# A change to a kernel

A Trainium2 kernel in Tile. Each change is traced through the code before it is run; then its result is given, and at the end why.

## The inputs

From the reference program:

~~~python
D_MODEL = 1024
BATCH = 1
SEQ = 512
DEPTH = 1
DILATED_GROUPS = ((128, 1), (512, 4), (2048, 16))
N_ATT_GROUPS = 3
ATT_HEADS_PER_GROUP = 4
ATT_HEAD_DIM = 128
ATT_WIDTH = N_ATT_GROUPS * ATT_HEADS_PER_GROUP * ATT_HEAD_DIM
ATT_OUT_WIDTH = ATT_HEADS_PER_GROUP * ATT_HEAD_DIM
ATT_Q_BLOCK = 128
ROPE_THETA = 500000.0
ROPE_DIMS = ATT_HEAD_DIM // 4
MLSTM_HEADS = 4
MLSTM_WIDTH = D_MODEL
MLSTM_HEAD_DIM = MLSTM_WIDTH // MLSTM_HEADS
MLSTM_CHUNK = 64
CONV_WIDTH = 4
D_FF = ((8 * D_MODEL // 3 + 127) // 128) * 128
RMS_EPS = 1e-6
COL_SIZES = (ATT_WIDTH, ATT_WIDTH, ATT_WIDTH, 2 * MLSTM_WIDTH, MLSTM_WIDTH, MLSTM_WIDTH,
             MLSTM_HEADS, MLSTM_HEADS, D_MODEL, D_MODEL)
IN_WIDTH = 3 * ATT_WIDTH + 4 * MLSTM_WIDTH + 2 * MLSTM_HEADS + 2 * D_MODEL
DEPTH_2 = 2
N_MIXERS = 2
N_HEADS = 16
HEAD_DIM = 64
N_KV_HEADS = 4
GROUP = N_HEADS // N_KV_HEADS
IDX_HEADS = 8
IDX_DIM = 64
TOPK_MAX = 256
Q_BLOCK = 128
ROPE_THETA_2 = 10000.0
CONV_WIDTH_2 = 3
def setup_inputs(seed=0):
    out = dict(first_inputs(seed))
    for name, value in second_inputs(seed + 1).items():
        if name != "x":
            out[name + "_2"] = value
    return out
def setup_inputs(seed=0):
    import zlib
    import numpy as np
    out = dict(_drawn_inputs(seed))
    spreads = {}
    factors = {'conv_b': 8.0,
     'mlstm_i_bias': 64.0,
     'ffn2_post_g': 3.201,
     'norm1_g_2': 6.359,
     'norm2_g_2': 8.0,
     'attn_q_norm_g_2': 8.0,
     'attn_k_norm_g_2': 8.0,
     'idx_k_ln_g_2': 8.0,
     'idx_k_ln_b_2': 8.0}
    for name, (base, spread) in spreads.items():
        noise = np.random.default_rng([zlib.crc32(name.encode()), seed]).standard_normal(out[name].shape)
        drawn = base * np.exp(spread * noise) if base else spread * noise
        out[name] = __import__('jax').numpy.asarray(drawn.astype(out[name].dtype))
    for name, factor in factors.items():
        out[name] = (out[name] * factor).astype(out[name].dtype)
    return out
~~~

## The kernel

This version passes the check below. Parts that the changes do not touch are left out, as marked.

~~~python
import math
from contextlib import ExitStack
import numpy as np
import concourse.bass as bass
import concourse.tile as tile
from concourse import mybir
from concourse._compat import with_exitstack
F32 = mybir.dt.float32
F32R = mybir.dt.float32r
BF = mybir.dt.bfloat16
I32 = mybir.dt.int32
AF = mybir.ActivationFunctionType
ALU = mybir.AluOpType
AX = mybir.AxisListType
P = 128
S = 512
D = 1024
ND = D // P
NT = S // P
DFF = 2816
EPS = 1e-6
NEG = -1e30
STAGES = ("ffn1", "mix", "ffn2", "dsa", "ffn3", "conv", "ffn4")
MIX_COLS = {}
# ... lines 25 to 29 left out
DSA_COLS = {"q": 0, "k": 1024, "v": 1280, "qi": 1536, "ki": 2048, "wi": 2112}
C_ID, C_INV, C_PERM, C_ZSEL, C_EXP, C_MASK, C_ROPC, C_ROPS, C_END = (
    0, 128, 130, 258, 458, 714, 1866, 2378, 2890)
C_KEEP = C_PERM
# ... lines 34 to 60 left out
class Weights:
    NRAW, NHL = 3, 4
    def __init__(self, nc, raw_pool, hl_pool, aside_pools, plan):
        self.nc, self.rp, self.hp, self.ap = nc, raw_pool, hl_pool, aside_pools
        self.units = []
        self.chunks = []
        for key, src, kt, cols, subs, aside in plan:
            self.chunks.append((src, kt, cols, len(self.units) + len(subs)))
            for s in subs:
                self.units.append((key, len(self.chunks) - 1, s, aside))
        self.raw = {}
        self.parts = {}
        self.n_load = self.n_split = self.n_take = self.n_done = self.n_ring = 0
        self.pool_lo = False
    def _load(self):
        src, kt, cols, _ = self.chunks[self.n_load]
        t = self.rp.tile([P, kt, cols], F32, tag="raw", name=f"raw{self.n_load}")
        self.nc.sync.dma_start(t, src)
        self.raw[self.n_load] = t
        self.n_load += 1
    def _loads(self):
        whole = 0
        if self.n_split < len(self.units):
            whole = self.units[self.n_split][1]
        else:
            whole = len(self.chunks)
        while self.n_load < min(len(self.chunks), whole + self.NRAW):
            self._load()
    def pump(self, most=None):
        nc = self.nc
        todo = len(self.units) if most is None else most
        while self.n_split < min(len(self.units), self.n_done + 2 * self.NHL) and todo:
# ... lines 93 to 100 left out
            hi, lo = (p.tile(shape, F32R, tag=t, name=f"{t}{self.n_split}") for p, t in pools)
# ... lines 102 to 108 left out
    def take(self, key):
        if self.n_split <= self.n_take:
            self.pump()
        assert self.units[self.n_take][0] == key, (self.units[self.n_take][0], key)
        got = self.parts.pop(self.n_take)
        self.n_take += 1
        return got
    def done(self):
        self.n_ring -= not self.units[self.n_done][3]
        self.n_done += 1
        self.pump()
def chunk_T(key, w, k0, kt, c0, cols, aside=False):
    src = w[k0 * P:(k0 + kt) * P, c0:c0 + cols].rearrange("(k p) c -> p k c", p=P)
    subs = [(0, kt, c, min(c + P, cols)) for c in range(0, cols, P)]
    return (key, src, kt, cols, subs, aside)
def chunk_N(key, w, k0, kt, c0, cols):
    src = w[k0 * P:(k0 + kt) * P, c0:c0 + cols].rearrange("(k p) c -> p k c", p=P)
    subs = [(k, k + 2, 0, cols) for k in range(0, kt, 2)]
    return (key, src, kt, cols, subs, False)
HALVES = ((0, 12), (12, 10))
def plan_out(key, w):
    plan = [chunk_T(key, w, 0, ND, c, 256) for c in range(0, D - 256, 256)]
    plan.append(chunk_T(key, w, 0, ND, D - 256, P))
    return plan + [chunk_T(key, w, k, ND // 2, D - P, P, True) for k in (0, ND // 2)]
# ... lines 133 to 146 left out
def plan_mix(A):
    w = A["w_in"][0]
    C = MIX_COLS
# ... lines 150 to 156 left out
    def qk(n):
        return [chunk_T("mix", w, 0, ND, C["qk"] + o + 256 * n, 256) for o in (0, 1024)]
# ... lines 159 to 171 left out
def plan_dsa(A):
    w = A["attn_w_in_2"][0]
    C = DSA_COLS
    plan = [chunk_T("dsa", w, 0, ND, C["ki"], 72)]
    plan += [chunk_T("dsa", w, 0, ND, C["qi"] + 256 * c, 256) for c in range(2)]
    plan.append(chunk_T("dsa", w, 0, ND, C["k"], 256))
    plan += [chunk_T("dsa", w, 0, ND, C["q"] + 256 * c, 256) for c in range(4)]
    plan.append(chunk_T("dsa", w, 0, ND, C["v"], 256))
    return plan + plan_out("dsa", A["attn_w_out_2"][0])
def plan_conv(A):
    w = A["conv_w_in_2"][0]
    plan = []
    for d in range(0, ND, 2):
        for n in (1, 2, 0):
            plan.append(chunk_T("conv", w, 0, ND, D * n + P * d, 256))
    return plan + plan_out("conv", A["conv_w_out_2"][0])
@with_exitstack
def body(ctx: ExitStack, tc: tile.TileContext, A: dict, consts: bass.AP, out: bass.AP,
# ... lines 190 to 193 left out
    cp = ctx.enter_context(tc.tile_pool(name="cst", bufs=1))
    bp = ctx.enter_context(tc.tile_pool(name="big", bufs=1))
    rawp = ctx.enter_context(tc.tile_pool(name="raw", bufs=Weights.NRAW))
    hlp = ctx.enter_context(tc.tile_pool(name="hl", bufs=Weights.NHL))
    tp = ctx.enter_context(tc.tile_pool(name="tmp", bufs=4))
    sp = ctx.enter_context(tc.tile_pool(name="side", bufs=2))
    sp1 = ctx.enter_context(tc.tile_pool(name="side1", bufs=2))
    cl = ctx.enter_context(tc.tile_pool(name="col", bufs=8))
    pmm = ctx.enter_context(tc.tile_pool(name="pmm", bufs=4, space=bass.MemoryType.PSUM))
    pbg = ctx.enter_context(tc.tile_pool(name="pbg", bufs=1, space=bass.MemoryType.PSUM))
    uniq = [0]
    def nm(s):
        uniq[0] += 1
        return f"{s}_{uniq[0]}"
    def big(tag, dt=F32, shape=(P, S)):
        return bp.tile(list(shape), dt, tag=tag, name=nm(tag))
    def tmp(shape=(P, S), dt=F32):
        return tp.tile(list(shape), dt, tag="t", name=nm("t"))
    def side(tag, shape, dt=F32):
        return sp.tile(list(shape), dt, tag=tag, name=nm(tag))
    def colt(shape=(P, 4)):
        return cl.tile(list(shape), F32, tag="col", name=nm("col"))
    def pm():
        return pmm.tile([P, S], F32, tag="mm", name=nm("mm"))
    def pb(tag):
        return pbg.tile([P, 1024], F32, tag=tag, name=nm(tag))
# ... lines 220 to 234 left out
    W = Weights(nc, rawp, hlp, (((sp, "ada_w"), (sp, "ada_w")), ((sp1, "wide"), (sp1, "wide"))), plan)
# ... lines 236 to 240 left out
    cst = cp.tile([P, C_KEEP], F32, tag="cst", name="cst")
    nc.scalar.dma_start(cst, consts[:, 0:C_KEEP])
    ident = cst[:, C_ID:C_ID + P]
    masks = cp.tile([P, 1152], BF, tag="masks", name="masks")
    nc.gpsimd.dma_start(masks, consts[:, C_MASK:C_MASK + 1152])
    dram = ctx.enter_context(tc.tile_pool(name="dram", bufs=1, space=bass.MemoryType.DRAM))
    inv_col, sgn_col = cst[:, C_INV:C_INV + 1], cst[:, C_INV + 1:C_INV + 2]
    W.pump()
    ones = cp.tile([P, P], F32, tag="ones", name="ones")
    nc.vector.memset(ones, 1.0)
    mhalf = cp.tile([P, 4], F32, tag="mhalf", name="mhalf")
    nc.vector.memset(mhalf, -0.5)
    rowsA = tmp((P, P))
    at = 0
# ... lines 255 to 264 left out
    assert at == P
    rowsB = tmp((P, P))
    nc.vector.memset(rowsB, 0.0)
    nc.scalar.dma_start(rowsB[0:64, :], A["conv_w"][0].rearrange("l (r p) -> (l r) p", p=P))
# ... lines 269 to 272 left out
    gb = cp.tile([P, 1], F32, tag="gb", name="gb")
# ... lines 274 to 276 left out
    cA = cp.tile([P, P], F32, tag="cA", name="cA")
    cB = cp.tile([P, P], F32, tag="cB", name="cB")
    for rows, cols in ((rowsA, cA), (rowsB, cB)):
        ps = pm()
        nc.tensor.transpose(ps[:, :P], rows, ident)
        nc.vector.tensor_copy(cols, ps[:, :P])
    def gcol(n, d, n_cols=1):
        c = colA[n] + d
        return cA[:, c:c + n_cols]
    half_post = {}
    for n in ("ffn1_post_g", "ffn2_post_g"):
        half_post[n] = cp.tile([P, ND], F32, tag="h" + n, name="h" + n)
        nc.vector.tensor_scalar(half_post[n], gcol(n, 0, ND), 0.5, None, op0=ALU.mult)
    X = [big(f"X{d}") for d in range(ND)]
    table = [None]
    def act(o, i, f, **kw):
        want = "nle" if f in (AF.Exp, AF.Ln) else "silu" if f == AF.Silu else "sig" if f == AF.Sigmoid else "sin" if f == AF.Sin else None
        if want is not None and want != table[0]:
            if want == "nle":
                nc.scalar.preload_act_table_set("natural_log_exp_and_others")
            table[0] = want
        nc.scalar.activation(o, i, f, **kw)
    csilu = cp.tile([P, ND], F32, tag="csilu", name="csilu")
    act(csilu, cB[:, 64:72], AF.Silu)
    class Sums:
        def __init__(self):
            self.acc = self.r = None
            self.n = [0, 0]
            self.rest = {}
            self.work = {}
        def square(self, t, h=None):
            c = cols_of(h)
            if self.n[h or 0] == 0:
                self.acc = self.acc or side("acc", (P, S))
                sq = self.acc
            else:
                sq = side("sq", (P, S))
            nc.scalar.activation(sq[:, c], t[:, c], AF.Square)
            for i in (0, 1) if h is None else (h,):
                self.n[i] += 1
            return sq
        def add(self, t, final, eng=None, h=None, sq=None):
            c = cols_of(h)
            sq = sq or self.square(t, h)
            if final:
                self.rest[h] = sq
            elif sq is not self.acc:
                (eng or nc.vector).tensor_tensor(self.acc[:, c], self.acc[:, c], sq[:, c], op=ALU.add)
        def gather(self, h=None):
            ps = pb("B" if h else "A")
            blocks = range(NT) if h is None else range(2 * h, 2 * h + 2)
            rest = {j: self.rest.get(j // 2, self.rest.get(None)) for j in blocks}
            todo = [(j, self.acc, rest[j] is None) for j in blocks]
            todo += [(j, rest[j], True) for j in blocks if rest[j] is not None]
            for i, (j, t, stop) in enumerate(todo):
                nc.tensor.matmul(ps[:, P * j:P * (j + 1)], t[:, P * j:P * (j + 1)], ones, start=i == 0,
                                 stop=stop, skip_group_check=True)
            v, y = colt(), colt()
            c = slice(blocks[0], blocks[-1] + 1)
            nc.vector.tensor_scalar(v[:, c], ps[:, P * blocks[0]:P * blocks[-1] + 1:P], 1.0 / D, EPS,
                                    op0=ALU.mult, op1=ALU.add)
            nc.gpsimd.tensor_tensor(y[:, c], v[:, c], mhalf[:, c], op=ALU.pow)
            self.work[h] = ps, blocks, c, v, y
        def root(self, h=None):
            _, _, c, v, y = self.work[h]
            z = colt()
            self.r = self.r or colt()
            nc.vector.tensor_tensor(z[:, c], y[:, c], y[:, c], op=ALU.mult)
            nc.vector.scalar_tensor_tensor(z[:, c], v[:, c], -0.5, z[:, c], op0=ALU.mult, op1=ALU.mult)
            nc.vector.scalar_tensor_tensor(self.r[:, c], z[:, c], 1.5, y[:, c], op0=ALU.add, op1=ALU.mult)
        def columns(self):
            self.gather()
            self.root()
        def spread(self, h=None):
            ps, blocks = self.work[h][:2]
            for j in blocks:
                nc.tensor.matmul(ps[:, S + P * j:S + P * (j + 1)], self.r[:, j:j + 1].to_broadcast([P, P]),
                                 ident, start=True, stop=True)
            return ps[:, S:2 * S]
    def cols_of(h):
        return slice(0, S) if h is None else slice(256 * h, 256 * h + 256)
    def mm3(ps, whi, wlo, hhi, hlo, start, stop):
        nc.tensor.matmul(ps, whi, hhi, start=start, stop=False)
        nc.tensor.matmul(ps, whi, hlo, start=False, stop=False)
        nc.tensor.matmul(ps, wlo, hhi, start=False, stop=stop)
    side_work = []
    slow_work = []
    deferred = []
    def step():
        todo, deferred[:] = deferred[:], []
        for f in todo:
            f()
        if side_work:
            try:
                next(side_work[0])
            except StopIteration:
                side_work.pop(0)
    def slow_step():
        if slow_work:
            try:
                next(slow_work[0])
            except StopIteration:
                slow_work.pop(0)
    def finish_side():
        while side_work or deferred:
            step()
    def one_T(key, rhs, m=P):
        hi, lo = W.take(key)
        ps = pm()
        n = len(rhs)
        for k in range(n):
            mm3(ps[:m], hi[:, k, :], lo[:, k, :], rhs[k][0], rhs[k][1], k == 0, k == n - 1)
        return ps
    beside = []
    def proj_T(key, n, rhs, evac, group=0, m=P, late=None, got=None, end=None):
        K = len(rhs)
        if group:
            parts = [W.take(key) for _ in range(group)]
            pss = [pm() for _ in range(group)]
            def products(c, ks, h):
                (hi, lo), ps, t = parts[c], pss[c], cols_of(h)
                for k in ks:
                    mm3(ps[:hi.shape[2], t], hi[:, k, :], lo[:, k, :], rhs[k][0][:, t], rhs[k][1][:, t],
                        k == 0, k == K - 1)
            cut = K - 3
            for k in range(K):
                t = cols_of(0)
                for w, x in ((0, 0), (1, 0), (0, 1)):
                    for c in range(group):
                        wt, ps = parts[c][w], pss[c]
                        nc.tensor.matmul(ps[:wt.shape[2], t], wt[:, k, :], rhs[k][x][:, t],
                                         start=k == 0 and w + x == 0, stop=k == K - 1 and x == 1)
                if beside:
                    beside.pop(0)()
            for k in range(cut):
                for c in range(group):
                    products(c, [k], 1)
            for c, ps in enumerate(pss):
                products(c, range(cut, K), 1)
                step()
                if late is None:
                    evac(c, ps)
                else:
                    if c == 0:
                        late.columns()
                    if c == group - 2:
                        got(late.spread())
                        for b in range(c):
                            evac(b, pss[b])
                    if c >= group - 2:
                        evac(c, ps)
                W.done()
        for c in range(group, n):
            if end and c == n - 1:
                two = [W.take(key), W.take(key)]
                def products(ps, ks, h):
                    t = cols_of(h)
                    for k in ks:
                        (hi, lo), kk = two[k // (K // 2)], k % (K // 2)
                        mm3(ps[:, t], hi[:, kk, :], lo[:, kk, :], rhs[k][0][:, t], rhs[k][1][:, t], k == 0, k == K - 1)
                last_in_halves(products, K, lambda ps, h: evac(c, ps, h), end)
                W.done()
                W.done()
                break
            ps = one_T(key, rhs, m)
            step()
            evac(c, ps)
            W.done()
            slow_step()
    def last_in_halves(products, K, evac, sums):
        p0, p1 = pm(), pm()
        products(p0, range(K), 0)
        evac(p0, 0)
        products(p1, range(K // 2), 1)
        sums().gather(0)
        products(p1, range(K // 2, K), 1)
        sums().root(0)
        evac(p1, 1)
    def in_halves(sums, make, between=None):
        todo = between or [lambda: sums.gather(1), lambda: sums.root(1)]
        Rs = big("R")
        for _ in half_maker(sums, make, 0, Rs):
            if todo:
                todo.pop(0)()
        beside.append(lambda: [None for _ in half_maker(sums, make, 1, Rs)])
    def half_maker(sums, make, h, Rs):
        R = sums.spread(h)
# ... lines 464 to 467 left out
        for d in range(ND):
# ... lines 469 to 473 left out
            if d == ND - 1:
                next(made[d], None)
            yield
    def proj_N(key, kt, lhs, evac, mids=()):
        pss = [pm() for _ in range(NT)]
        for k0 in range(0, kt, 2):
            hi, lo = W.take(key)
# ... lines 481 to 483 left out
            for k, j in order:
                ahi, alo = lhs(k, j)
                s, e = k == 0, k == kt - 1
                nc.tensor.matmul(pss[j], ahi, hi[:, k - k0, :], start=s, stop=False)
                nc.tensor.matmul(pss[j], ahi, lo[:, k - k0, :], start=False, stop=False)
                nc.tensor.matmul(pss[j], alo, hi[:, k - k0, :], start=False, stop=e)
                if e and j < len(mids) and mids[j]:
                    mids[j]()
            step()
            if k0 + 2 < kt:
                W.done()
        for j in range(NT):
            evac(j, pss[j])
        W.done()
    def split(hi, lo, src):
        nc.scalar.copy(hi, src)
        nc.vector.tensor_tensor(lo, src, hi.bitcast(F32), op=ALU.subtract)
    def h_tiles():
        return [(big(f"H{d}", F32R), big(f"L{d}", F32R)) for d in range(ND)]
    xs = [None]
    def x_square(d, h=None):
        if d == 0 and not h:
            xs[0] = Sums()
        return xs[0].square(X[d], h)
    def x_done(d, h=None, soon=True, sq=None):
        sq = sq or x_square(d, h)
        xs[0].add(X[d], d == ND - 1 and (soon or h == 1), nc.gpsimd if d < 5 or h is not None else nc.vector, h, sq)
    def gain_only(n):
        H = h_tiles()
        def make(d, h=None):
            hi, lo = H[d]
            g, t = gcol(n, d), cols_of(h)
            nc.scalar.activation(hi[:, t], X[d][:, t], AF.Copy, scale=g)
            return lambda: nc.vector.scalar_tensor_tensor(lo[:, t], X[d][:, t], g, hi.bitcast(F32)[:, t],
                                                          op0=ALU.mult, op1=ALU.subtract)
        return H, make
    def to_sbuf(ps, tag):
        t = big(tag)
        nc.scalar.copy(t, ps)
        return t
    left_over = []
    def times_norm(out, a, d, t, R, Rs):
        if d % 2:
            nc.gpsimd.tensor_tensor(out, a, Rs[:, t], op=ALU.mult)
        else:
            nc.vector.tensor_tensor(out, a, R[:, t], op=ALU.mult)
    def normed(gains, shift):
        H = h_tiles()
        def make(d, h, R, Rs):
            t = cols_of(h)
            hi, lo = H[d]
            xr = tmp()[:, t]
            times_norm(xr, X[d][:, t], d, t, R, Rs)
            yield
            nc.vector.tensor_scalar(xr, xr, gains(d), shift(d), op0=ALU.mult, op1=ALU.add)
            nc.scalar.copy(hi[:, t], xr)
            yield
            nc.vector.tensor_tensor(lo[:, t], xr, hi.bitcast(F32)[:, t], op=ALU.subtract)
        in_halves(xs[0], make, left_over)
        return H
    def ffn(key, H, late, down, end, closing=None):
        R = None
        def got(ps):
            nonlocal R
            R = to_sbuf(ps, "R")
        for half, (t0, nt) in enumerate(HALVES):
            acts = [(big(f"U{2 * i}", F32R), big(f"U{2 * i + 1}", F32R)) for i in range(nt)]
            sil = {}
            def evac(c, ps):
                q, up, i = c // 4, (c % 4) // 2, c % 2
                if not up:
                    s = tmp()
                    if late is not None:
                        nc.vector.tensor_tensor(s, ps, R, op=ALU.mult)
                        act(s, s, AF.Silu)
                    else:
                        act(s, ps, AF.Silu)
                    sil[2 * q + i] = s
                else:
                    s = sil.pop(2 * q + i)
                    nc.vector.tensor_tensor(s, s, ps, op=ALU.mult)
                    if late is not None:
                        nc.gpsimd.tensor_tensor(s, s, R, op=ALU.mult)
                    split(*acts[2 * q + i], s)
            proj_T(key, 2 * nt, H, evac, group=0 if half else 4, late=None if half else late, got=got)
            kh = nt // 2
            def products(ps, parts, ks, h=None):
                t = cols_of(h)
                for k in ks:
                    (hi, lo), kk = parts[k // kh], k % kh
                    mm3(ps[:, t], hi[:, kk, :], lo[:, kk, :], acts[k][0][:, t], acts[k][1][:, t], k == 0, k == nt - 1)
# ... lines 575 to 607 left out
        def make(d, h, R, Rs):
            t = cols_of(h)
            times_norm(F[d][:, t], F[d][:, t], d, t, R, Rs)
            yield
            nc.vector.scalar_tensor_tensor(X[d][:, t], F[d][:, t], gains(d), X[d][:, t], op0=ALU.mult, op1=ALU.add)
            lo = more(d, h) if more else None
            square = x_square(d, h)
            yield
            if lo:
                lo()
            x_done(d, h, not more, square)
# ... lines 619 to 627 left out
        for _ in first:
# ... lines 629 to 636 left out
        def go_on():
            next(second)
        left_over.extend([go_on] * 3 + [lambda: (next(second), next(second, None), xs[0].gather(1)),
                                        lambda: None, lambda: xs[0].root(1)])
    def ffn_block1(n, H, following):
        F = [None] * ND
        sums = Sums()
        def down(half, d, ps, h=None):
            t = cols_of(h)
            if half == 0:
                F[d] = big(f"F{d}")
                nc.scalar.copy(F[d], ps)
            else:
                nc.vector.tensor_tensor(F[d][:, t], F[d][:, t], ps[:, t], op=ALU.add)
                sums.add(F[d], d == ND - 1, nc.gpsimd if d < 5 else nc.vector, h)
        def closing():
            while slow_work:
                slow_step()
            if not following and "dsa" in stages:
                modulation_end()
# ... lines 657 to 661 left out
    arow = cp.tile([P, P], F32, tag="arow", name="arow")
    modc = cp.tile([P, 96], F32, tag="modc", name="modc")
    gsc = cp.tile([P, 4, ND], F32, tag="gsc", name="gsc")
    def modulation(layers=(0, 1)):
        todo = [(layer, cg, k) for layer in layers for cg in range(8) for k in range(ND)]
        loaded = {}
        def load(i):
            if i < len(todo):
                layer, cg, k = todo[i]
                loaded[i] = side("ada_w", (P, 768))
                nc.gpsimd.dma_start(loaded[i], A["ada_w_2"][layer, k * P:(k + 1) * P, 768 * cg:768 * (cg + 1)])
        waiting = []
        def reduce(layer, cg, acc):
            ps = pb("A")
            nc.tensor.matmul(ps[0:1, 0:512], ones[:, 0:1], acc[:, 0:512], start=True, stop=True)
            nc.tensor.matmul(ps[0:1, 512:768], ones[:, 0:1], acc[:, 512:768], start=True, stop=True)
            for h in range(2):
                row = side("sq", (P, S))
                nc.scalar.copy(row[0:1, 0:384], ps[0:1, 384 * h:384 * (h + 1)])
                r0 = 48 * layer + 6 * cg + 3 * h
                nc.sync.dma_start(arow[r0:r0 + 3, :], row[0:1, 0:384])
        load(0)
        for i, (layer, cg, k) in enumerate(todo):
            load(i + 1)
            w = loaded.pop(i)
            if k == 0:
                acc = sp1.tile([P, 768], F32, tag="wide", name=nm("wide"))
                nc.vector.tensor_scalar(acc, w, csilu[:, 0:1], None, op0=ALU.mult)
            else:
                nc.vector.scalar_tensor_tensor(acc, w, csilu[:, k:k + 1], acc, op0=ALU.mult, op1=ALU.add)
            if k == 1 and waiting:
                reduce(*waiting.pop())
            if k == ND - 1:
                waiting.append((layer, cg, acc))
            yield
        while waiting:
            reduce(*waiting.pop())
    def modulation_end():
        br = tmp((96, P))
        nc.sync.dma_start(br, A["ada_b_2"].rearrange("l (r p) -> (l r) p", p=P))
        nc.vector.tensor_tensor(br, arow[0:96], br, op=ALU.add)
        ps = pm()
        nc.tensor.transpose(ps[:, 0:96], br, ident[0:96, 0:96])
        nc.vector.tensor_copy(modc, ps[:, 0:96])
        for layer in range(2):
            for i, n in enumerate(("norm1_g_2", "norm2_g_2")):
                sc = modc[:, 48 * layer + 24 * i + 8:48 * layer + 24 * i + 16]
                nc.vector.scalar_tensor_tensor(gsc[:, 2 * layer + i, :], sc, 1.0,
                                               gcol(n, ND * layer, ND), op0=ALU.add, op1=ALU.mult)
    def mod(layer, what, d):
        c = 48 * layer + 8 * what + d
        return modc[:, c:c + 1]
    def ada_norm(layer, i):
        return normed(lambda d: gsc[:, 2 * layer + i, d:d + 1], lambda d: mod(layer, 3 * i, d))
    def gated(layer, i):
        def add(d, ps, h=None):
            t = cols_of(h)
            nc.vector.scalar_tensor_tensor(X[d][:, t], ps[:, t], mod(layer, 3 * i + 2, d), X[d][:, t],
                                           op0=ALU.mult, op1=ALU.add)
        return add
    final_stage = stages[-1]
    leaving = []
    def give(d):
        ps = pb("B")
        for j in range(NT):
            nc.tensor.transpose(ps[:, P * j:P * (j + 1)], X[d][:, P * j:P * (j + 1)], ident)
        o = tmp((P, NT, P))
        nc.scalar.copy(o, ps[:, 0:S])
        nc.sync.dma_start(out[0, :, P * d:P * (d + 1)].rearrange("(j p) c -> p j c", p=P), o)
    def ffn_block2(key, layer, is_last):
        H = ada_norm(layer, 1)
        add = gated(layer, 1)
        def down(half, d, ps, h=None):
            add(d, ps, h)
            if half:
                if is_last:
                    leaving.append(d)
                else:
                    x_done(d, h)
# ... lines 741 to 743 left out
    def conv_block(layer):
        H = ada_norm(layer, 0)
        add = gated(layer, 0)
        Z = [(big(f"U{2 * i}", F32R), big(f"U{2 * i + 1}", F32R)) for i in range(ND)]
        hold = {}
        def evac(c, ps):
            dp, what, i = c // 6, (c % 6) // 2, c % 2
            d = 2 * dp + i
            if what == 0:
                hold[i] = tmp()
                nc.scalar.copy(hold[i], ps)
            elif what == 1:
                t = hold[i]
                nc.vector.tensor_tensor(t, t, ps, op=ALU.mult)
                y = tmp()
                c0 = colA["conv_w_2"]
                w = [cA[:, c0 + ND * j + d:c0 + ND * j + d + 1] for j in range(3)]
                nc.scalar.activation(y, t, AF.Copy, scale=w[2])
                nc.vector.scalar_tensor_tensor(y[:, 1:], t[:, :S - 1], w[1], y[:, 1:], op0=ALU.mult, op1=ALU.add)
                nc.vector.scalar_tensor_tensor(y[:, 2:], t[:, :S - 2], w[0], y[:, 2:], op0=ALU.mult, op1=ALU.add)
                hold[i] = y
            else:
                y = hold.pop(i)
                nc.vector.tensor_tensor(y, y, ps, op=ALU.mult)
                split(*Z[d], y)
        proj_T("conv", 24, H, evac, group=4)
        def evac_out(d, ps, h=None):
            add(d, ps, h)
            x_done(d, h)
        proj_T("conv", ND, Z, evac_out, end=lambda: xs[0])
    def rstd_wide(out, v, t, scale, bias):
        act(t, v, AF.Ln, scale=scale, bias=bias)
        act(out, t, AF.Exp, scale=-0.5)
    def mixer(H, following):
        xsum = xs[0]
        keep = dram.tile([ND, P, S], F32, name="keep_x")
# ... lines 780 to 782 left out
        acol = cp.tile([P, NT, 4], F32, tag="acol", name="acol")
        gates_out = {}
        def gate_rows():
# ... lines 786 to 808 left out
            M = t2[0:4]
# ... lines 810 to 822 left out
        R = None
        rcol = cp.tile([P, 2, 4], F32, tag="rcol", name="rcol")
        def norms(ps):
            nonlocal R
            R = to_sbuf(ps, "R")
            for d in range(ND):
                nc.sync.dma_start(keep[d], X[d])
            nc.vector.tensor_copy(rcol[:, 0], xsum.r)
            ps = pb("B")
            for r in range(4):
                nc.tensor.transpose(ps[:, P * r:P * (r + 1)], R[:, r:S:4], ident)
            nc.vector.tensor_copy(rcol[:, 1], ps[:, 0:S:P])
        wg_raw = tmp((P, ND, 8))
        nc.scalar.dma_start(wg_raw, A["w_in"][0][:, MIX_COLS["i"]:MIX_COLS["i"] + 8].rearrange("(k p) c -> p k c", p=P))
        att = [(big(f"F{2 * i}", F32R), big(f"F{2 * i + 1}", F32R)) for i in range(4)]
        QK = {}
        def att_heads(hh):
# ... lines 840 to 842 left out
            def scores(r):
# ... lines 844 to 847 left out
                nc.tensor.matmul(ps[:, 640:768], q[2][:, rs], k[2][:, rs], start=True, stop=True)
                pr = side("ada_w", (P, 768))
                m0, m, l = colt((P, 1)), colt((P, 1)), colt((P, 1))
                m_at = (3 - r) * P
# ... lines 852 to 859 left out
            def transposed(pr):
                ps = pb("B")
                for b in range(6):
                    nc.tensor.transpose(ps[:, P * b:P * (b + 1)], pr[:, P * b:P * (b + 1)], ident)
                pt = sp1.tile([P, 768], F32, tag="wide", name=nm("wide"))
                nc.scalar.copy(pt, ps[:, 0:768])
                return ps[:, 768:896], pt
            def values(r, ps, pt):
                vs = [va[0, x] for x in range(4)] + [va[1, r], va[2, r]]
                for b, v in enumerate(vs):
                    nc.tensor.matmul(ps, v[:, vc], pt[:, P * b:P * (b + 1)], start=(b == 0), stop=(b == 5))
                hi, lo = att[hh]
                nc.scalar.copy(hi[:, r:S:4], ps)
                nc.vector.tensor_tensor(lo[:, r:S:4], ps, hi.bitcast(F32)[:, r:S:4], op=ALU.subtract)
            last = None
            for r in range(5):
                if last is not None:
                    got = transposed(last)
                if r < 4:
                    nxt = scores(r)
                if last is not None:
                    values(r - 1, *got)
                last = nxt
                yield
        gates = None
        def values_and_gates():
            nonlocal gates
            for g in range(3):
                for r in range(4):
                    va[g, r] = big(f"U{12 + 4 * g + r}")
                proj_N("mix", ND, lambda k, r: (H[k][0][:, r:S:4], H[k][1][:, r:S:4]),
                       lambda r, ps, g=g: nc.scalar.activation(va[g, r], ps, AF.Copy, scale=rcol[:, 1, r:r + 1]))
                if g == 0:
                    wg_hi, wg_lo = big("F0", F32R, (P, ND, 64)), big("F1", F32R, (P, ND, 64))
                    nc.vector.memset(wg_hi.bitcast(F32), 0.0)
                    nc.vector.memset(wg_lo.bitcast(F32), 0.0)
                    for c0, s0 in ((0, 0), (32, 4)):
                        split(wg_hi[:, :, c0:c0 + 4], wg_lo[:, :, c0:c0 + 4], wg_raw[:, :, s0:s0 + 4])
            ps = pm()
            for k in range(ND):
                mm3(ps[0:64], wg_hi[:, k, :], wg_lo[:, k, :], H[k][0], H[k][1], k == 0, k == ND - 1)
            gates = side("acc", (P, S))
            nc.vector.tensor_tensor(gates[0:36], ps[0:36], R[0:36], op=ALU.mult)
            nc.scalar.activation(gates[0:36], gates[0:36], AF.Identity, bias=gb[0:36, :])
        for hh in range(4):
            base = 6 * (hh % 2)
            QK[hh] = [big(f"U{base + i}") for i in range(6)]
            def evac(c, ps, hh=hh):
                t = QK[hh][c]
                nc.vector.tensor_tensor(t.rearrange("p (r n) -> p n r", r=4), ps.rearrange("p (n r) -> p n r", r=4),
                                        R.rearrange("p (n r) -> p n r", r=4), op=ALU.mult)
                x1 = t[0:32]
                t1, t2 = side("acc", (P, S)), side("sq", (P, S))
                nc.vector.stream_shuffle(t2[0:32], x1, [(i + 16) % 32 for i in range(32)])
                nc.gpsimd.tensor_tensor(t1[0:32], x1, ropc[0:32], op=ALU.mult)
                nc.gpsimd.tensor_tensor(t2[0:32], t2[0:32], rops[0:32], op=ALU.mult)
                nc.vector.tensor_tensor(x1, t1[0:32], t2[0:32], op=ALU.add)
            if hh:
                proj_T("mix", 6, H, evac)
            else:
                proj_T("mix", 6, H, evac, group=4, late=xsum, got=norms)
                values_and_gates()
            side_work.append(att_heads(hh))
        side_work.append(gate_rows())
        part = [None] * ND
        def evac_ga(d, ps):
            part[d] = big(f"X{d}")
            nc.vector.tensor_tensor(part[d], ps, R, op=ALU.mult)
        proj_T("mix", ND, H, evac_ga)
        def att_gates():
            for d in range(ND):
                act(part[d], part[d], AF.Sigmoid)
                if d % 4 == 3:
                    yield
        side_work.append(att_gates())
        qk = {}
        def qk_tile(n, i, is_k):
            o = 4 * n + i + 2 * is_k
            return big(f"U{o}" if o < 12 else f"U{o + 8}")
        def evac_qk(n):
            def evac(c, ps):
                is_k, i = c // 2, c % 2
                t = 8 * is_k + 2 * n + i
                x, y = tmp(), qk_tile(n, i, is_k)
                w = [cB[:, 16 * j + t:16 * j + t + 1] for j in range(4)]
                b = gcol("conv_b", t)
                nc.vector.tensor_tensor(x, ps, R, op=ALU.mult)
                nc.scalar.activation(y, x, AF.Identity, scale=w[3], bias=b)
                for sh in (1, 2, 3):
                    nc.vector.scalar_tensor_tensor(y[:, sh:], x[:, :S - sh], w[3 - sh], y[:, sh:],
                                                   op0=ALU.mult, op1=ALU.add)
                qk[n, is_k, i] = y
            return evac
        vm = {}
        ml_raw = {}
        W.pool_lo = True
        proj_T("mix", 4, H, evac_qk(0))
        finish_side()
        def mlstm_head(n):
# ... lines 959 to 965 left out
            nc.tensor.matmul(ps[:, S:2 * S], sel2, gio[32:36], start=True, stop=True)
            E0, E1 = side("ada_w", (P, 768)), side("ada_w", (P, 768))
            em = side("sq", (P, S))
            where = [(E0, 0), (E1, 0), (E0, 512), (E1, 384)]
            for j in range(NT):
# ... lines 971 to 974 left out
            nc.scalar.copy(em, ps[:, S:2 * S])
            yield
            for i in range(2):
                for is_k in range(2):
                    act(qk[n, is_k, i], qk[n, is_k, i], AF.Silu)
            yield
            def score(ps, o, j):
                for i in range(2):
                    nc.tensor.matmul(ps[:, o:o + S - P * j], k[i][:, P * j:P * (j + 1)], q[i][:, P * j:],
                                     start=(i == 0), stop=(i == 1))
            def weigh(t, ps):
                nc.vector.scalar_tensor_tensor(t, ps, 1.0 / 16.0, t, op0=ALU.mult, op1=ALU.mult)
# ... lines 987 to 991 left out
            weigh(E1[:, 0:512], ps[:, 512:1024])
            yield
            ps = pb("A")
            score(ps, 0, 2)
            weigh(E0[:, 512:768], ps[:, 0:256])
            den = ps[:, S:2 * S]
            yield
            num = pb("B")
            for i in range(2):
# ... lines 1001 to 1017 left out
            nc.vector.tensor_tensor(s0, s0, s1, op=ALU.add)
            yield
            ps = pb("A")
            nc.tensor.matmul(ps[:, 0:S], ones, s0, start=True, stop=True)
            nc.vector.tensor_tensor(em, em, ps[:, 0:S], op=ALU.add)
            act(s1, em, AF.Ln, scale=1.0 / 256.0)
            act(s1, s1, AF.Exp, scale=-0.5)
            yield
            nc.vector.tensor_tensor(s0, s1, s1, op=ALU.mult)
            nc.vector.scalar_tensor_tensor(s0, em, -0.5 / 256.0, s0, op0=ALU.mult, op1=ALU.mult)
# ... lines 1028 to 1031 left out
            ml_raw[n] = raw
            yield
        for g in range(2):
            for j in range(NT):
                vm[g, j] = big(f"U{12 + 4 * g + j}")
            proj_N("mix", ND, lambda k, j: (H[k][0][:, P * j:P * (j + 1)], H[k][1][:, P * j:P * (j + 1)]),
                   lambda j, ps, g=g: nc.scalar.activation(vm[g, j], ps, AF.Copy, scale=rcol[:, 0, j:j + 1]))
            if g == 0:
                side_work.append(mlstm_head(0))
# ... lines 1041 to 1044 left out
        def sig(c, ps):
            s = gated_by[c] = tmp()
            nc.vector.tensor_tensor(s, ps, R, op=ALU.mult)
            act(s, s, AF.Sigmoid)
        proj_T("mix", ND, att, lambda d, ps: nc.vector.tensor_tensor(part[d], part[d], ps, op=ALU.mult))
        ML = [None] * ND
        def evac_o(d, ps):
            n, i = d // 2, d % 2
            while n not in ml_raw:
                step()
            s = tmp()
            nc.vector.tensor_tensor(s, ps, R, op=ALU.mult)
            act(s, s, AF.Sigmoid)
            nc.vector.tensor_tensor(s, s, ml_raw[n][i], op=ALU.mult)
            tags = [(0, 1), (1, 1)] if i == 0 else [(0, 0), (1, 0)]
            def tag(j, is_k):
                o = 4 * n + j + 2 * is_k
                return f"U{o}" if o < 12 else f"U{o + 8}"
# ... lines 1063 to 1066 left out
        W.pool_lo = False
        merged = [None] * ND
        for dp in range(0, ND, 2):
            proj_T("mix", 2, H, sig)
            def evac_ml(c, ps):
                d = dp + c
                s = gated_by.pop(c)
                nc.vector.tensor_tensor(s, s, ps, op=ALU.mult)
                e = nc.vector if d >= ND - 2 else nc.gpsimd
                e.tensor_tensor(part[d], part[d], s, op=ALU.add)
            def merge(some):
                for d in some:
                    merged[d] = (big(f"H{d}", F32R), big(f"L{d}", F32R))
                    split(*merged[d], part[d])
                    X[d] = big(f"X{d}")
                    nc.sync.dma_start(X[d], keep[d])
            if dp == ND - 2:
                deferred.append(lambda: (merge(range(0, 3)), deferred.append(lambda: merge(range(3, 6)))))
            proj_T("mix", 2, ML, evac_ml)
        merge(range(6, ND))
        F = [None] * ND
        sums = Sums()
        def evac_out(d, ps, h=None):
            t = cols_of(h)
            if not h:
                F[d] = big(f"F{d}")
            nc.scalar.copy(F[d][:, t], ps[:, t])
            sums.add(F[d], d == ND - 1, nc.gpsimd if d < 5 else nc.vector, h)
        proj_T("mix", ND, merged, evac_out, group=4, end=lambda: sums)
        H, make = gain_only(following) if following else (None, None)
        post_norm(F, sums, lambda d: gcol("mix_post_g", d), make)
        return H
    trig = {}
    def angles():
        pos = big("F0", I32)
        nc.gpsimd.dma_start(pos, A["positions_2"].to_broadcast([P, S]))
        ang, k = big("F1"), big("F2")
        nc.vector.tensor_copy(ang, pos)
        nc.vector.tensor_scalar(ang, ang, inv_col, None, op0=ALU.mult)
        cos, sin = big("rc"), big("rs")
        magic = 12582912.0
        two_pi = 2.0 * math.pi
        c1 = 6.28125
        c2 = float((np.float32(two_pi - c1).view(np.uint32) & np.uint32(0xFFFFF000)).view(np.float32))
        c3 = two_pi - c1 - c2
        near_pi = float(np.float32(3.1415925))
        yield
        for o, turn, add in ((cos, 0.25, math.pi / 2), (sin, 0.0, 0.0)):
            nc.vector.tensor_scalar(k, ang, 1.0 / two_pi, turn, op0=ALU.mult, op1=ALU.add)
            nc.vector.tensor_scalar(k, k, magic, None, op0=ALU.add)
            nc.vector.tensor_scalar(k, k, -magic, None, op0=ALU.add)
            yield
            nc.vector.scalar_tensor_tensor(o, k, -c1, ang, op0=ALU.mult, op1=ALU.add)
            for c in (c2, c3):
                nc.vector.scalar_tensor_tensor(o, k, -c, o, op0=ALU.mult, op1=ALU.add)
            yield
            nc.vector.tensor_scalar(o, o, add, near_pi, op0=ALU.add, op1=ALU.min)
            nc.vector.tensor_scalar(o, o, -near_pi, None, op0=ALU.max)
            act(o, o, AF.Sin)
            yield
        nc.vector.tensor_scalar(sin, sin, sgn_col, None, op0=ALU.mult)
        trig["cos"], trig["sin"] = cos, sin
    def newton(y, v, scale, t):
        nc.vector.tensor_tensor(t, y, y, op=ALU.mult)
        nc.vector.scalar_tensor_tensor(t, v, -0.5 * scale, t, op0=ALU.mult, op1=ALU.mult)
        nc.vector.scalar_tensor_tensor(y, t, 1.5, y, op0=ALU.add, op1=ALU.mult)
    def dsa_block(layer):
        some = sp1.tile([P, 768], F32, tag="wide", name="dsa_consts")
        nc.scalar.dma_start(some[:, 0:C_MASK - C_ZSEL], consts[:, C_ZSEL:C_MASK])
        H = ada_norm(layer, 0)
        cos, sin = trig["cos"], trig["sin"]
        wscale = 8.0 ** -0.5 * 64.0 ** -0.5
        def rope(raw, n=P, then=None):
            t = tmp()[0:n]
            for a in range(0, n, 64):
                nc.sync.dma_start(t[a:a + 32], raw[a + 32:a + 64])
                nc.sync.dma_start(t[a + 32:a + 64], raw[a:a + 32])
            nc.gpsimd.tensor_tensor(raw, raw, cos[0:n], op=ALU.mult)
            def rest():
                nc.gpsimd.tensor_tensor(t, t, sin[0:n], op=ALU.mult)
                nc.vector.tensor_tensor(raw, raw, t, op=ALU.add)
                if then:
                    deferred.append(then)
            deferred.append(rest)
        QI = [big(f"U{i}") for i in range(4)]
        kiA, kiB = big("U4"), big("U5")
        KZ = [(big(f"U{6 + 2 * g}"), big(f"U{7 + 2 * g}")) for g in range(4)]
# ... lines 1154 to 1156 left out
        def evac_qi(c, ps):
            nc.scalar.copy(QI[c], ps)
            rope(QI[c])
        ready = []
        wcol = cp.tile([P, P], F32, tag="arow", name="wcol")[:, 0:8 * NT].rearrange("p (j h) -> p j h", h=8)
        def evac_ki(c, ps):
# ... lines 1163 to 1165 left out
            def rest():
# ... lines 1167 to 1172 left out
                nc.vector.tensor_scalar(wcol, pw[:, 0:288].rearrange("p (j c) -> p j c", c=72)[:, :, 64:72],
                                        wscale, None, op0=ALU.mult)
                v, y = side("sq", (P, S))[0:64], side("sq", (P, S))[0:64]
                nc.scalar.activation(v, x, AF.Square)
                def more():
# ... lines 1178 to 1181 left out
                    act(y, y, AF.Exp, scale=-0.5)
                    newton(y, v, 1.0, side("acc", (P, S))[0:64])
                    nc.vector.tensor_tensor(x, x, y, op=ALU.mult)
                    nc.vector.tensor_scalar(x, x, cB[0:64, 74:75], cB[0:64, 75:76], op0=ALU.mult, op1=ALU.add)
                    def last():
                        nc.scalar.copy(kiA[0:64], x)
                        nc.scalar.copy(kiB[64:128], x)
                        ready.append(True)
                    rope(x, 64, last)
                deferred.append(more)
            deferred.append(rest)
        proj_T("dsa", 5, H, lambda c, ps: evac_qi(c - 1, ps) if c else evac_ki(c, ps), group=4)
        sel = [None] * NT
        sel_t = big("U22", BF, (P, 2, S))
        sel_u = big("U23", BF, (P, 2, S))
        sel[0] = masks[:, 896:1024]
        TAKEN = -3e38
# ... lines 1199 to 1247 left out
        def squares(t, ps, start, stop):
            sq = side("acc", (P, S))
            nc.scalar.activation(sq, ps, AF.Square)
            def add():
                nc.tensor.matmul(ss[0:20, 0:S] if t >= 2 else ss[0:20, S:2 * S], zsel[:, t, :], sq,
                                 start=start, stop=stop)
            deferred.append(lambda: deferred.append(add))
        kraw = [big("F5"), big("F0")]
        def evac_k(c, ps):
# ... lines 1257 to 1260 left out
            def rest():
                v, y = tmp()[0:4], sp1.tile([P, 768], F32, tag="wide", name=nm("wide"))[0:4, 0:S]
# ... lines 1263 to 1266 left out
                def more():
                    for t in range(2):
                        p1 = pm()
                        nc.tensor.matmul(p1, kexp[t], y, start=True, stop=True)
                        o = kraw[t]
                        nc.vector.tensor_tensor(o, o, p1, op=ALU.mult)
                        def last(t=t, o=o):
                            for i, (a, b) in ((0, KZ[2 * t]), (1, KZ[2 * t + 1])):
                                nc.scalar.copy(a[0:64], o[64 * i:64 * i + 64])
                                nc.scalar.copy(b[64:128], o[64 * i:64 * i + 64])
                        rope(o, then=last)
# ... lines 1278 to 1280 left out
        W.pool_lo = True
        proj_T("dsa", 2, H, evac_k)
        Q = [big(f"U{14 + i}") for i in range(8)]
        def evac_q(c, ps):
            nc.scalar.activation(Q[c], ps, AF.Copy, scale=cB[:, 72:73])
            squares(2 + c, ps, c == 0, c == 7)
            rope(Q[c])
        V = [big("F6"), big("F7")]
        def evac_v(c, ps):
            raw = tmp()
            nc.scalar.copy(raw, ps)
            def rest():
                pt = pm()
                for j in range(NT):
                    nc.tensor.transpose(pt[:, P * j:P * (j + 1)], raw[:, P * j:P * (j + 1)], ident)
                for jj in range(2):
                    nc.scalar.copy(V[jj].rearrange("p (j c) -> p j c", j=2)[:, :, P * c:P * (c + 1)],
                                   pt[:, 256 * jj:256 * (jj + 1)].rearrange("p (j c) -> p j c", j=2))
            deferred.append(rest)
# ... lines 1300 to 1303 left out
        ps = pm()
# ... lines 1305 to 1312 left out
        O = [(big(f"H{i}", F32R), big(f"L{i}", F32R)) for i in range(8)]
# ... lines 1314 to 1335 left out
        def transposed(u):
            j, hp = units[u]
            n = P * (j + 1)
            ps = pb("AB"[u % 2])
            trans[u] = []
            for i, pr in enumerate(probs.pop(u)):
                for b in range(j + 1):
                    nc.tensor.transpose(ps[:, S * i + P * b:S * i + P * (b + 1)], pr[:, P * b:P * (b + 1)], ident)
            for i in range(2):
                pt = side("ada_w", (P, 768)) if i else sp1.tile([P, 768], F32, tag="wide", name=nm("wide"))
                nc.scalar.copy(pt[:, 0:n], ps[:, S * i:S * i + n])
                trans[u].append(pt)
# ... lines 1348 to 1370 left out
        W.pool_lo = False
        finish_side()
        add = gated(layer, 0)
        def evac_out(d, ps, h=None):
            add(d, ps, h)
            x_done(d, h)
# ... lines 1377 to 1380 left out
        ps = pm()
# ... lines 1382 to 1389 left out
        for _ in modulation(mod_layers):
# ... lines 1391 to 1394 left out
    for n, st in enumerate(stages):
        following = pre.get(stages[n + 1]) if n + 1 < len(stages) else None
        if st in ("ffn1", "ffn2"):
# ... lines 1398 to 1401 left out
            H = ffn_block1(st, H, following)
        elif st == "mix":
            H = mixer(H, following)
# ... lines 1405 to 1427 left out
_INS = ['x', 'ffn1_pre_g', 'ffn1_w_gate', 'ffn1_w_up', 'ffn1_w_down', 'ffn1_post_g', 'mix_pre_g',
# ... lines 1429 to 1434 left out
def build(inputs, first=0, last=len(STAGES)):
    import concourse.bacc as bacc
    nc = bacc.Bacc("TRN2", target_bir_lowering=False, num_devices=1)
    arrays, A = {}, {}
    for name in _INS:
        a = np.ascontiguousarray(inputs[name])
        arrays[f"in_{name}_dram"] = a
        A[name] = nc.dram_tensor(f"in_{name}_dram", a.shape, mybir.dt.from_np(a.dtype), kind="ExternalInput").ap()
    arrays["consts_dram"] = shape_constants()
    consts = nc.dram_tensor("consts_dram", arrays["consts_dram"].shape, F32, kind="ExternalInput").ap()
    out = nc.dram_tensor("out_0_dram", (1, S, D), F32, kind="ExternalOutput").ap()
    with tile.TileContext(nc) as tc:
        body(tc, A, consts, out, first, last)
    return nc, arrays
def kernel(**inputs):
    from concourse.bass_utils import run_bass_kernel_spmd
    nc, arrays = build(inputs)
    r = run_bass_kernel_spmd(nc, [arrays], core_ids=[0])
    return r.results[0]["out_0_dram"]
~~~

## The check

Each version is built for the chip and then run in the instruction-level simulator with its race detector on. The run must end, and the outputs must be finite and agree with the reference within bounds. A version can fail by a data race, a semaphore race, a deadlock, NaN or inf, wrong values, a read of memory that it has not written, or a refusal by the build. The simulator fills memory that was never written with NaN and refuses most reads of bytes that still belong to an earlier tile. Tile gives a tile its slot at its first write; tiles of one tag take their slots in the order in which the code first writes them, while other ready work may be reordered; a deadlock over slots is found when the kernel is built.

## Change 1, to the kernel above

~~~diff
--- before.py
+++ after.py
@@ -344,9 +344,6 @@
             nc.vector.tensor_tensor(z[:, c], y[:, c], y[:, c], op=ALU.mult)
             nc.vector.scalar_tensor_tensor(z[:, c], v[:, c], -0.5, z[:, c], op0=ALU.mult, op1=ALU.mult)
             nc.vector.scalar_tensor_tensor(self.r[:, c], z[:, c], 1.5, y[:, c], op0=ALU.add, op1=ALU.mult)
-        def columns(self):
-            self.gather()
-            self.root()
         def spread(self, h=None):
             ps, blocks = self.work[h][:2]
             for j in blocks:
@@ -398,7 +395,7 @@
                 for k in ks:
                     mm3(ps[:hi.shape[2], t], hi[:, k, :], lo[:, k, :], rhs[k][0][:, t], rhs[k][1][:, t],
                         k == 0, k == K - 1)
-            cut = K - 3
+            cut = K - 4
             for k in range(K):
                 t = cols_of(0)
                 for w, x in ((0, 0), (1, 0), (0, 1)):
@@ -411,20 +408,22 @@
             for k in range(cut):
                 for c in range(group):
                     products(c, [k], 1)
+            if late:
+                late.gather()
             for c, ps in enumerate(pss):
                 products(c, range(cut, K), 1)
+                if late and c == 0:
+                    late.root()
+                    continue
                 step()
-                if late is None:
-                    evac(c, ps)
-                else:
-                    if c == 0:
-                        late.columns()
-                    if c == group - 2:
-                        got(late.spread())
-                        for b in range(c):
-                            evac(b, pss[b])
-                    if c >= group - 2:
-                        evac(c, ps)
+                if late and c == 1:
+                    got(late.spread())
+                    evac(0, pss[0])
+                evac(c, ps)
+                while late and len(deferred) > 1:
+                    deferred.pop(0)()
+                if late and c == 1:
+                    W.done()
                 W.done()
         for c in range(group, n):
             if end and c == n - 1:
@@ -909,11 +908,11 @@
                 nc.vector.tensor_tensor(t.rearrange("p (r n) -> p n r", r=4), ps.rearrange("p (n r) -> p n r", r=4),
                                         R.rearrange("p (n r) -> p n r", r=4), op=ALU.mult)
                 x1 = t[0:32]
-                t1, t2 = side("acc", (P, S)), side("sq", (P, S))
+                t1, t2 = tmp(), side("sq", (P, S))
                 nc.vector.stream_shuffle(t2[0:32], x1, [(i + 16) % 32 for i in range(32)])
                 nc.gpsimd.tensor_tensor(t1[0:32], x1, ropc[0:32], op=ALU.mult)
                 nc.gpsimd.tensor_tensor(t2[0:32], t2[0:32], rops[0:32], op=ALU.mult)
-                nc.vector.tensor_tensor(x1, t1[0:32], t2[0:32], op=ALU.add)
+                deferred.append(lambda: nc.vector.tensor_tensor(x1, t1[0:32], t2[0:32], op=ALU.add))
             if hh:
                 proj_T("mix", 6, H, evac)
             else:
@@ -1106,6 +1105,8 @@
         cos, sin = big("rc"), big("rs")
         magic = 12582912.0
         two_pi = 2.0 * math.pi
+        for _ in range(6):
+            yield
         c1 = 6.28125
         c2 = float((np.float32(two_pi - c1).view(np.uint32) & np.uint32(0xFFFFF000)).view(np.float32))
         c3 = two_pi - c1 - c2
~~~

### Trace

1. Hunks in diff order.
- `Sums.columns` is removed; `gather` and `root` remain.
- `cut = K - 3` becomes `K - 4`: which second-half products run per `k` across the group, in the `mm` banks.
- The group tail of `proj_T`: `late.gather()` before the column loop, `late.root()` after column 0, `got` and two evacuations at column 1, a drain of `deferred`, and two `W.done()` at column 1. It touches PSUM tag `A`, tag `col`, and the weight ring.
- The rotary evacuation: `t1` moves from tag `acc` (2 slots) to tag `t` (4 slots), and the last add goes into `deferred`.
- `angles`: six more yields; tags `F0`, `F1`, `F2`, `rc`, `rs`.

2. Is `columns` still called? The only printed caller was `late.columns()`, which the diff replaces. Parts of `post_norm`, `ffn` and the end of `body` are left out, so a call there cannot be excluded by reading. The printed `last_in_halves` and `in_halves` call `gather` and `root` directly. No printed fault.

3. Does `cut` break accumulation? K is 8 for every printed group, so `cut` is 4. Second half: k = 0..3 for c = 0..3, then k = 4..7 for c = 0, then for c = 1, and so on. Each bank sees k = 0..7 in order, with start at `k == 0` and stop at `k == K - 1`. The Trainium skill's PSUM page says a starting matmul clears the bank's bits but not its data. The first half is complete by then and receives no further product, so its sums stay. The order within a bank is unchanged.

4. Does the earlier `late.gather()` read squares that are not yet emitted? It now precedes the first `step()`, where the old code had a step first. The sums could be incomplete only if something in `deferred` or `beside` still owed an `x_done`. `beside` is popped once per k in the first loop, before `gather`. In the printed `post_norm` piece, `lo()` and `x_done(d, h, not more, square)` sit in one segment. In the old code `products(0, ...)` for the second half read all of H, k = 7 included, before any step. So the lo part for d = 7 was emitted before any step, and its `x_done` in the same segment. Part of `post_norm` is left out, but this follows from the printed order. `self.rest` is therefore filled when `gather` reads it.

5. Can tag `A` deadlock? Its one slot is first written by `gather`, and its last reader is `got(late.spread())`. Side work that writes another `A` tile between them would put a matmul on PE ahead of `spread` and wait for ever. Now one `step()`, at c = 1, lies between. Before, those at c = 1 and c = 2 did. The piece of side work that lands there is now the first one instead of the second and third. For `angles` the first piece is a DMA into `pos`, a `tensor_copy`, a `tensor_scalar` and tile calls; none uses PSUM. `modulation` uses `pb("A")`, but its printed drain is by `slow_step`, which the group loop never calls. What else is queued at that point is left out.

6. `spread` needs `self.r`, which `root` writes on VectorE after column 0. `root` reads `v` and `y` from `gather` through `self.work[None]`; the call order is gather, root, spread. Tag `col` takes v, y, z, r: four of eight slots. `norms` copies `xsum.r` right after, inside `got`. `if late` sees a `Sums`, which defines neither `__len__` nor `__bool__`, so it is true.

7. Run the group with `late`. c = 0: products, root, continue; no `W.done`. c = 1: products, step, got, evac(0), evac(1), then two `W.done`. c = 2 and c = 3: one each. Total four, matching four takes. Could the first done free unit 0 too soon? Column 0's last product was emitted a trip earlier, and the second done frees unit 1 after its products. The body of `pump` is partly left out, but its counters only lag by one for one trip.

8. Consumers of early `got`: in `ffn`, evac(0) and evac(1) are gates (c % 4 is 0 and 1) and put two `t` tiles into `sil`; evac(2) and evac(3) pop them. R is set before evac(0). In `mixer`, `norms` writes R and then transposes it into `pb("B")`; PE waits for ScalarE's copy, which depends only on `spread`. PSUM `mm`: four banks are held, and columns 4 and 5 ask for more after all four were evacuated.

9. The deferred add: does the lambda capture the wrong tile? `x1`, `t1`, `t2` are locals of one `evac` call, so each closure has its own. Slots: evac(0) and evac(1) take both `sq` slots and two `t` slots, with `wg_raw` a third `t`. Then `while late and len(deferred) > 1` emits add 0. At c = 2 the step emits add 1 before evac(2) asks for `sq`. From c = 4 on, each step precedes the next evac. Unprinted `ropc`/`rops` storage in lines 780 to 782 could also hold `t` slots; the page does not show it.

10. Could `modulation` rows collide with the pending `t2`? After evac(c), `slow_step` may write two `sq` rows while one `t2` is held. Row 0 takes the other slot, and its DMA releases it without needing the add. If row 1 instead needed `t2`'s slot, only ScalarE would stand waiting, and the printed add on VectorE needs GpSimd's products alone. Neither closes a cycle.

11. Is QK read before the delayed add? For hh = 0 the last add is pending when `values_and_gates` runs; `proj_N` calls `step()`, which runs `deferred` first. For hh = 1..3, `att_heads(hh)` is queued, and the next `step()` again empties `deferred` before `next(side_work[0])`. So the adds precede the heads' matmuls in the traced order, and Tile adds the waits. Operands: three SBUF views starting at partition 0, so the two inputs share a quadrant, as the Trainium skill's VectorE page asks.

12. `angles`: 1 + 2 × 3 = 7 yields become 13, so 14 calls end it. `F1` and `F2` stay in use until call 12, and an `F1` or `F2` tile written by `ffn` before that would deadlock. Where `angles` is queued is left out. `rc`/`rs` must be ready at `trig["cos"]` in `dsa_block`, and mixer and ffn output use F, so the first half of `ffn2` is the plausible place. Its 24 columns give 23 steps now, against 14 needed, if nothing stands ahead.

13. Weighing: no printed line shows a certain fault. The riskiest new access is the add into `x1` after its evacuation, closed by `todo, deferred[:] = deferred[:], []` at the head of `step()`. Next is the later release of `F1`/`F2`, where the step count leaves room. What remains is in unseen lines: a caller of `columns`, the place of `angles`, the holders of `t`. The version is expected to pass.

Verdict before the run: it passes the check (chance of passing: 82 in 100).

### Result

The version passed the check.

## Why change 1 passed

A near version deadlocked:

~~~text
DeadlockException: Deadlock detected!
Tile sq_373_3431 (needed by I-3432, InstStreamShuffle from kernel.py::913) is waiting for a slot of tag 'sq' of pool 'side' (bufs=2); all of that tag's slots are held by sq_369_3419, sq_371_3425.
Tile raw51_3461 (needed by I-3462, InstDMACopy from kernel.py::78) is waiting for a slot of tag 'raw' of pool 'raw' (bufs=3); all of that tag's slots are held by raw48_2930, raw49_3370, raw50_3385.
Tile whi86_3570 (needed by I-3572, InstTensorCopy from kernel.py::103) is waiting for a slot of tag 'whi' of pool 'hl' (bufs=4); all of that tag's slots are held by whi82_3435, whi83_3457, whi84_3495, whi85_3531.
[cut]
~~~

From that version to this one:

~~~diff
--- before.py
+++ after.py
@@ -345,7 +345,4 @@
             nc.vector.scalar_tensor_tensor(z[:, c], v[:, c], -0.5, z[:, c], op0=ALU.mult, op1=ALU.mult)
             nc.vector.scalar_tensor_tensor(self.r[:, c], z[:, c], 1.5, y[:, c], op0=ALU.add, op1=ALU.mult)
-        def columns(self):
-            self.gather()
-            self.root()
         def spread(self, h=None):
             ps, blocks = self.work[h][:2]
@@ -399,5 +396,5 @@
                     mm3(ps[:hi.shape[2], t], hi[:, k, :], lo[:, k, :], rhs[k][0][:, t], rhs[k][1][:, t],
                         k == 0, k == K - 1)
-            cut = K - 3
+            cut = K - 4
             for k in range(K):
                 t = cols_of(0)
@@ -412,18 +409,20 @@
                 for c in range(group):
                     products(c, [k], 1)
+            if late:
+                late.gather()
             for c, ps in enumerate(pss):
                 products(c, range(cut, K), 1)
+                if late and c == 0:
+                    late.root()
+                    continue
                 step()
-                if late is None:
-                    evac(c, ps)
-                else:
-                    if c == 0:
-                        late.columns()
-                    if c == group - 2:
-                        got(late.spread())
-                        for b in range(c):
-                            evac(b, pss[b])
-                    if c >= group - 2:
-                        evac(c, ps)
+                if late and c == 1:
+                    got(late.spread())
+                    evac(0, pss[0])
+                evac(c, ps)
+                while late and len(deferred) > 1:
+                    deferred.pop(0)()
+                if late and c == 1:
+                    W.done()
                 W.done()
         for c in range(group, n):
@@ -1107,4 +1106,6 @@
         magic = 12582912.0
         two_pi = 2.0 * math.pi
+        for _ in range(6):
+            yield
         c1 = 6.28125
         c2 = float((np.float32(two_pi - c1).view(np.uint32) & np.uint32(0xFFFFF000)).view(np.float32))
~~~

The place most likely to break is tag `sq`, two slots in pool `side`. Each rotary `evac` takes one for `t2` and holds it until the deferred add has read it. So at most two evacuations may be written before an add is emitted.

In the near version, at c = 2, `if c == group - 2` evacuates columns 0 and 1 and `if c >= group - 2` evacuates column 2, with no `step()` between them. The message shows this: `sq_373_3431`, needed by a StreamShuffle, waits while `sq_369_3419` and `sq_371_3425` hold both slots. The numbers rise evenly, as three consecutive `evac` calls would give. The two adds that free the slots come later in the code. The shuffle is a VectorE instruction and so are the adds, so they likely stand behind it on that queue. The raw and `whi` waits are likely the pile-up behind.

Here only columns 0 and 1 are evacuated at c = 1. `deferred.pop(0)()` emits add 0, and the `step()` at c = 2 emits add 1 before `evac(2)` asks for a slot.

The deciding rule is the code's `bufs=2`, with the message confirming it. Before the change the add ran inside `evac`, so three calls in a row were safe.

On a chip. No chip run of this version is shown, and a pass in the simulator leaves that open.

The trace in hindsight. The forecast was right, and step 9 decided it: two `sq` slots taken at c = 1, add 0 drained, add 1 emitted by the step at c = 2. Its count agrees with the near version's message.

Step 13 names the delayed add and `step()` as the riskiest access, while the near run shows slot room to be the tight point; step 9 had already closed that.

Steps 2, 4, 5, 7, 9 and 12 rest partly on left-out lines. Step 12's place for `angles` is a guess, though its counts hold (7 yields to 13, 23 steps). The pass settles for this build the doubts about a hidden caller of `columns`, the holders of `t`, and the later release of `F1` and `F2`.

To carry over. When a tile's last reader is moved into a deferred list, count how many producers are written before that list is next emptied, and compare it with the tag's `bufs`, above all where several evacuations run back to back.
